# A change to a kernel

A Trainium2 kernel in raw Bass. Each change is traced through the code before it is run; then its result is given, and at the end why.

## The inputs

From the reference program:

~~~python
D_MODEL = 1024
BATCH = 1
SEQ = 512
DEPTH = 2
CHUNK = 64
N_MIXERS = 2
N_A_LAYERS = (DEPTH + 1) // 2
N_B_LAYERS = DEPTH // 2
RMS_EPS = 1e-6
A_HEADS = 16
A_HEAD_DIM = D_MODEL // A_HEADS
A_KV_RANK = D_MODEL // 4
A_IDX_HEADS = 8
A_IDX_DIM = 64
A_TOPK_MAX = 256
A_QBLOCK = 128
A_SPLITS = [A_HEADS * A_HEAD_DIM,
            A_HEADS * A_HEAD_DIM + A_KV_RANK,
            A_HEADS * A_HEAD_DIM + A_KV_RANK + A_IDX_HEADS * A_IDX_DIM,
            A_HEADS * A_HEAD_DIM + A_KV_RANK + A_IDX_HEADS * A_IDX_DIM + A_IDX_DIM]
A_IN_COLS = A_SPLITS[-1] + A_IDX_HEADS
B_K_HEADS = 8
B_V_HEADS = 16
B_HEAD_DIM = 128
B_CONV = 4
B_KEY_WIDTH = B_K_HEADS * B_HEAD_DIM
B_VAL_WIDTH = B_V_HEADS * B_HEAD_DIM
B_CONV_WIDTH = 2 * B_KEY_WIDTH + B_VAL_WIDTH
B_IN_COLS = B_CONV_WIDTH + B_VAL_WIDTH + 2 * B_V_HEADS
P_HEADS = 8
P_N_KEYS = 128
P_N_EXPERTS = P_N_KEYS * P_N_KEYS
P_QUERY_DIM = 256
P_HALF = P_QUERY_DIM // 2
P_TOPK = 16
P_TOKEN_BLOCK = 128
def setup_inputs(seed: int = 0) -> dict:
    key = jax.random.key(seed)
    ks = jax.random.split(key, 20)
    nrm = jax.random.normal
    D = D_MODEL
    dt = jnp.exp(jax.random.uniform(ks[10], (N_B_LAYERS, B_V_HEADS),
                                    minval=float(np.log(1e-3)), maxval=float(np.log(0.1))))
    return {
        "x": nrm(ks[0], (BATCH, SEQ, D), jnp.float32),
        "c": nrm(ks[1], (BATCH, D), jnp.float32),
        "a_w_in": nrm(ks[2], (N_A_LAYERS, D, A_IN_COLS)) * D ** -0.5,
        "a_kv_norm": 1.0 + 0.02 * nrm(ks[3], (N_A_LAYERS, A_KV_RANK)),
        "a_w_uk": nrm(ks[4], (N_A_LAYERS, A_KV_RANK, A_HEADS, A_HEAD_DIM)) * A_KV_RANK ** -0.5,
        "a_w_uv": nrm(ks[5], (N_A_LAYERS, A_KV_RANK, A_HEADS, A_HEAD_DIM)) * A_KV_RANK ** -0.5,
        "a_w_out": nrm(ks[6], (N_A_LAYERS, A_HEADS * A_HEAD_DIM, D)) * (A_HEADS * A_HEAD_DIM) ** -0.5,
        "b_w_in": nrm(ks[7], (N_B_LAYERS, D, B_IN_COLS)) * D ** -0.5,
        "b_conv": nrm(ks[8], (N_B_LAYERS, B_CONV, 1, B_CONV_WIDTH)) * B_CONV ** -0.5,
        "b_a_log": jnp.log(jax.random.uniform(ks[9], (N_B_LAYERS, B_V_HEADS), minval=1.0, maxval=16.0)),
        "b_dt_bias": dt + jnp.log(-jnp.expm1(-dt)),
        "b_out_norm": 1.0 + 0.02 * nrm(ks[11], (N_B_LAYERS, B_HEAD_DIM)),
        "b_w_out": nrm(ks[12], (N_B_LAYERS, B_VAL_WIDTH, D)) * B_VAL_WIDTH ** -0.5,
        "p_w_q": nrm(ks[13], (DEPTH, D, P_HEADS * P_QUERY_DIM)) * D ** -0.5,
        "p_sub_keys": nrm(ks[14], (DEPTH, P_HEADS, 2, P_N_KEYS, P_HALF)) * P_HALF ** -0.5,
        "p_u": nrm(ks[15], (DEPTH, P_N_EXPERTS, D)) * D ** -0.5,
        "p_v": nrm(ks[16], (DEPTH, P_N_EXPERTS, D)),
        "ada_w": nrm(ks[17], (DEPTH, D, 6 * D)) * (0.5 * D ** -0.5),
        "ada_b": 0.02 * nrm(ks[18], (DEPTH, 6 * D)),
        "final_norm": 1.0 + 0.02 * nrm(ks[19], (D,)),
    }
def setup_inputs(seed=0):
    import zlib
    import numpy as np
    out = dict(_drawn_inputs(seed))
    spreads = {}
    factors = {'a_kv_norm': 3.215, 'b_out_norm': 4.607, 'final_norm': 2.833}
    for name, (base, spread) in spreads.items():
        noise = np.random.default_rng([zlib.crc32(name.encode()), seed]).standard_normal(out[name].shape)
        drawn = base * np.exp(spread * noise) if base else spread * noise
        out[name] = __import__('jax').numpy.asarray(drawn.astype(out[name].dtype))
    for name, factor in factors.items():
        out[name] = (out[name] * factor).astype(out[name].dtype)
    return out
~~~

## The kernel

This version passes the check below. Parts that the changes do not touch are left out, as marked.

~~~python
import math
from contextlib import ExitStack, contextmanager
import concourse.bass as bass
from concourse import mybir
from concourse.alu_op_type import AluOpType as ALU
F32 = mybir.dt.float32
F32R = mybir.dt.float32r
BF16 = mybir.dt.bfloat16
U32 = mybir.dt.uint32
I32 = mybir.dt.int32
ACT = mybir.ActivationFunctionType
AX = mybir.AxisListType
ds = bass.ds
P = 128
T = 512
TT = T // P
D = 1024
KD = D // P
EPS = 1e-6
CHUNK = 64
HEADS, HD, RANK = 16, 64, 256
# ... lines 22 to 24 left out
PAIR_STEPS = HEADS // 2 * TT
# ... lines 26 to 30 left out
ADA_ROWS_AT = {10: 6, 11: 7}
ADA_COLUMNS_AT = {4: -1, 5: -1, 6: 0, 7: 0, 8: 6, 9: 7}
LOW_BY_POOL = 8
KEYS_AT = [0, 0, 0, 1, 1, 2, 2, 2]
LAG = 3
HALF = T // 2
# ... lines 37 to 43 stand in the diff
NEG, TAKEN = -1.0e30, -3.0e38
KH, VH, BD = 8, 16, 128
PAIRS = VH // 2
STEPS = VH // 4 * TT
SOLVES = 7
C_BETA = 2 * KH * BD + 2 * VH * BD
HB = 32
PH, NK, TOPK = 8, 128, 16
# ... lines 52 to 118 left out
def hybrid_trunk(nc, x_t, c_t, ada_w, ada_b, a_w_in, a_kv_norm, a_w_uk, a_w_uv, a_w_out, b_w_in, b_conv,
# ... lines 120 to 122 left out
    def sem(name):
        if name not in sems:
            sems[name] = ctx.enter_context(nc.semaphore(name))
        return sems[name]
# ... lines 127 to 130 left out
    with ctx:
        bank = [ctx.enter_context(nc.psum_tensor(f"bank{b}", [P, T], F32)) for b in range(8)]
        psum_full = [sem(f"psum_full{b}") for b in range(8)]
        psum_free = [sem(f"psum_free{b}") for b in range(8)]
        xT = sb("xT", [P, KD, T])
        hT = sb("hT", [P, KD, T])
        rstd = sb("rstd", [P, T])
# ... lines 138 to 140 left out
        ones = sb("ones", [P, P])
# ... lines 142 to 147 left out
        part = ExitStack()
# ... lines 149 to 166 left out
        half_ring = sb("half_ring", [P, 2, KD, HALF], where=stage_)
        stage_.close()
        aw = sb("aw", [P, 2, 2, KD, P], F32R, where=part)
        vA = sb("vA", [P, TT, HEADS * HD], where=part)
        c_in = sb("c_in", [P, KD], where=part)
        cond = sb("cond", [P, KD, 32], where=part)
        adab = sb("adab", [P, 2, 6 * KD], where=part)
        half_part = sb("half_part", [P, HALF], where=part)
# ... lines 175 to 194 left out
        part = ExitStack()
# ... lines 196 to 213 left out
        I = sb("I", [P, TT, PM, TOPK], where=stage_)
# ... lines 215 to 221 left out
        eq = [sb(f"eq{q}", [P, PH, 4, n], where=stage_) for q, n in enumerate(AMONG)]
# ... lines 223 to 249 left out
        part = ExitStack()
# ... lines 251 to 262 left out
        OT = sb("OT", [P, VH, T], where=part)
# ... lines 264 to 307 left out
        S = sb("S", [P, 2, 4, P], where=solve_)
        on = sb("on", [P, 2, 4, P], where=solve_)
# ... lines 310 to 339 left out
                            ("act_loaded0", 16 * (NK // 4)), ("act_loaded1", 16 * (NK // 4)))[x - 2]
            return sem(name), before
        pack_dram = dram("pack_scratch", [VH, P, 5, T])
        def late_chunk(c):
            return (vA[:, :, :].rearrange("p a (b c) -> p (a b) c", c=T),
# ... lines 345 to 350 stand in the diff
            return w_ring[:, m % 2, :, :]
        def out_loaded(m):
            if 2 <= m < 2 + OUT_AHEAD:
                name, before = (("x_loaded", 32), ("small_loaded", 48), ("narrow_loaded", 16), ("ukv_loaded", 32))[m - 2]
                return sem(name), before
            return sem(f"raw_loaded{m % 2}"), None
        def late_loaded(c):
            if c < 2:
                return sem(f"half_loaded{c}"), 16 * (HALVES // 2 + 1)
# ... lines 360 to 369 left out
        marks = {}
        @block.tensor
        def _(pe):
# ... lines 373 to 391 left out
            def narrow_columns(b, rows, width):
                take(b)
                for tt in range(TT):
                    mm = nc.tensor.matmul(bank[b][:, tt * width:(tt + 1) * width], rows[:, tt * P:(tt + 1) * P],
                                          stacked[:, 0:width], start=True, stop=True)
                mm.then_inc(psum_full[b], 1)
            def ada_rows(n):
                s, b = n % 2, ada_bank(n)
                if n in (2, 3):
                    pe.wait_ge(sem(f"half_loaded{s}"), 16)
# ... lines 402 to 404 left out
                for k in range(KD):
                    r = 32 * (k % 4)
                    mm = nc.tensor.matmul(bank[b][r:r + 32, :], cond[:, k, :], ada_slot(n)[:, k, :],
# ... lines 408 to 410 left out
            def ada_columns(n):
                b = 2 + 2 * (n % 2)
                pe.wait_ge(psum_free[b], marks[f"ada{n}"])
                for c in range(4):
                    mm = nc.tensor.matmul(bank[3][:, 4 * n + c:4 * n + c + 1], ada_part[:, n % 2, c * P:(c + 1) * P],
                                          ones[:, 0:1], start=True, stop=True)
                return mm
            def summed_columns(n):
# ... lines 419 to 424 left out
                for c in range(4):
                    mm = nc.tensor.matmul(bank[4][:, 4 * n + c:4 * n + c + 1], part[:, c * P:(c + 1) * P],
                                          ones[:, 0:1], start=True, stop=True)
                return mm
            def norm_added(stage, times):
# ... lines 430 to 432 left out
                for k in order:
# ... lines 434 to 437 left out
                    for tt in range(TT):
                        mm = nc.tensor.matmul(bank[2][:, tt:tt + 1], hT[:, k, tt * P:(tt + 1) * P], ones[:, 0:1],
# ... lines 440 to 443 left out
                for tt in range(TT):
                    mm = nc.tensor.matmul(bank[2][:, tt * P:(tt + 1) * P], rstd[:, tt:tt + 1].to_broadcast([P, P]), ident[:, :],
# ... lines 446 to 458 left out
            def add_square(k):
# ... lines 460 to 462 left out
                mm = nc.tensor.matmul(bank[2][:, :], ones[:, :], hT[:, k, :], start=(k == 0), stop=(k == KD - 1))
# ... lines 464 to 470 left out
            def attention():
# ... lines 472 to 493 left out
                for r in range(2):
                    mm = nc.tensor.matmul(bank[2][:, :], ones[:, :], ckv_sq[:, r, :], start=(r == 0), stop=(r == 1))
# ... lines 496 to 551 left out
                mark("heads")
                base = dict(marks["heads"])
# ... lines 554 to 562 left out
                def turn_probs(m):
                    tt = m % TT
                    for a in range(2):
                        b = 4 + a
                        pe.wait_ge(sem("prob_ready"), 2 * m + a + 1)
                        take(b)
                        for st in range(tt + 1):
                            mm = nc.tensor.transpose(bank[b][:, st * P:(st + 1) * P],
# ... lines 571 to 590 stand in the diff
                        pe.wait_ge(psum_free[4 + a], base[4 + a] + TT * (hp + 1))
                    take(b)
                    for st in range(TT):
                        for a in range(2):
                            r = HD * a
# ... lines 596 to 598 left out
                def out_tile(m, first=0, last=KD):
# ... lines 600 to 603 left out
                    for k in range(first, last):
                        if m == 0:
                            pe.wait_ge(psum_free[6], base[6] + VALUE_STEPS + k + 1)
# ... lines 607 to 612 left out
                for m in range(PAIR_STEPS + LAG + 1):
                    if m < PAIR_STEPS:
                        logits(m)
                    if m == PAIR_STEPS + LAG - 1:
                        mark("attn_out")
                        out_tile(0, 0, KD - 2)
                    if LAG <= m < PAIR_STEPS + LAG:
                        turn_probs(m - LAG)
                    if m >= TT + LAG and (m - LAG) % TT == 0:
                        outputs((m - LAG) // TT - 1)
# ... lines 623 to 634 stand in the diff
            def late_rows():
                for c, b in enumerate(late_bank):
                    loaded, before = late_loaded(c)
                    pe.wait_ge(loaded, before + 16)
                    take(b)
                    for k in range(KD):
                        r = 32 * (k % 4)
                        mm = nc.tensor.matmul(bank[b][r:r + 32, :], cond[:, k, :], late_chunk(c)[:, k, :],
                                              start=(k < 4), stop=(k >= KD - 4))
                    mm.then_inc(psum_full[b], 1)
            def late_columns():
# ... lines 646 to 648 left out
                for c in range(LATE):
                    for q in range(TT):
                        mm = nc.tensor.matmul(bank[6][:, TT * c + q:TT * c + q + 1], rows[:, c, q * P:(q + 1) * P],
                                              ones[:, 0:1], start=True, stop=True)
                mm.then_inc(psum_full[6], 1)
            def peer(l):
# ... lines 655 to 699 left out
                for n, src in enumerate((TS[:, :, :, :].rearrange("p t h k -> p (t h k)"), Ef[:, 0, :], Ef[:, 1, :])):
# ... lines 701 to 754 left out
            def deltanet():
# ... lines 756 to 785 left out
                nc.tensor.matmul(bank[2][:, n:2 * n], ones[:, :], g_all, start=True, stop=True).then_inc(psum_full[2], 1)
                def length(i, q):
                    pe.wait_ge(sem("mixer_squares"), 2 * i + q + 1)
                    take(5 + q)
                    nc.tensor.matmul(bank[5 + q][:, :], ones[:, :], sq[:, q, :], start=True, stop=True
                                     ).then_inc(psum_full[5 + q], 1)
                def decays(i, a):
                    pe.wait_ge(sem("gsel_ready"), i + 1)
                    take(2 + a)
                    for tt in range(TT):
                        mm = nc.tensor.matmul(bank[2 + a][:, tt * P:(tt + 1) * P],
                                              gsel[:, tt, a:a + 1].to_broadcast([P, P]), tri[:, :],
# ... lines 798 to 836 left out
                base = dict(marks["gdn_groups"])
                def solved(m, s, h):
                    f = solve_number(m, s, h)
                    pe.wait_ge(psum_free[5 + f % 3], base[5 + f % 3] + f // 3 + 1)
                def solve(m, s, h):
# ... lines 842 to 849 left out
                    for tt in range(TT):
# ... lines 851 to 853 left out
                        elif s == 1:
                            out, left, right = bank[b][:, c], Pb[:, p, h, tt, :], Ys[:, x, tt, :]
                        elif s == 2:
                            out, left, right = bank[b][0:CHUNK, q], Ys[0:CHUNK, x, tt, 0:CHUNK], Pb[0:CHUNK, p, h, tt, 0:CHUNK]
                        elif s == 3:
                            out, left, right = bank[b][0:CHUNK, q], E2[CHUNK:P, p, h, tt, :], Qs[CHUNK:P, x, tt, CHUNK:P]
                        elif s == 4:
                            out, left, right = bank[b][0:CHUNK, q], T64[:, x, tt, :], Y2[:, x, tt, :]
                        elif s == 5:
# ... lines 863 to 876 left out
                def turn_outputs(n):
                    take(4)
                    pe.wait_ge(psum_free[2 + n % 2], base[2 + n % 2] + n // 2 + 1)
# ... lines 880 to 954 left out
        def _(sp):
# ... lines 956 to 962 left out
            def load_ada(n):
                l, j, s = n // 12, n % 12, n % 2
                if n >= ADA_FIRST + 2:
                    sp.wait_ge(sem("ada_summed"), ada_summed(n - 2))
                elif n >= ADA_FIRST:
                    sp.wait_ge(psum_full[2 + 2 * s], marks[f"ada{n - ADA_FIRST}"])
# ... lines 969 to 976 stand in the diff
            sp.dma_start(c_in[:, :], c_t).then_inc(sem("x_loaded"), 16)
            sp.dma_start(xT[:, :, :], x_t.rearrange("(k p) t -> p k t", p=P)).then_inc(sem("x_loaded"), 16)
            load_ada(0)
            load_ada(1)
            sp.dma_start(adab[:, :, :], ada_b).then_inc(sem("small_loaded"), 16)
# ... lines 982 to 985 left out
            def attention():
# ... lines 987 to 997 left out
                to = slot(0)
                kcols = a_w_in[:, C_KI:C_KI + ID].rearrange("(k p) c -> p k c", p=P)
                sp.dma_start(to[:, :, 0:ID], kcols).then_inc(sem("kidx_half"), 16)
                sp.dma_start(to[:, :, ID:P], kcols).then_inc(sem("raw_loaded0"), 16)
# ... lines 1002 to 1013 left out
                def load_out(m):
# ... lines 1015 to 1017 left out
                    elif m >= 2 + OUT_AHEAD:
# ... lines 1019 to 1021 left out
                sp.wait_ge(psum_full[(KD - 1) % 2], marks["heads"][(KD - 1) % 2])
# ... lines 1023 to 1026 left out
                for n in range(2, HALVES):
# ... lines 1028 to 1033 left out
                sp.wait_ge(psum_full[6], marks["heads"][6] + VALUE_STEPS + KD)
                for c in range(LATE):
                    load_late(c)
            def peer(l):
# ... lines 1038 to 1106 left out
                for n in range(U_LAST):
                    if n + 4 < U_LAST:
                        load_up(n % 4, NK - U_LAST + n + 4)
                    elif n + 4 < U_LAST + 3:
# ... lines 1111 to 1138 left out
            def deltanet():
# ... lines 1140 to 1208 left out
                base = marks["gdn_groups"]
                def after_solve(m, s, h):
                    f = solve_number(m, s, h)
                    sp.wait_ge(psum_full[5 + f % 3], base[5 + f % 3] + f // 3 + 1)
# ... lines 1213 to 1223 left out
                def load_inverses(m):
                    p, k = m % 2, slice(2 * TT * m, 2 * TT * (m + 1))
                    for f, to in enumerate((Pb, PTb)):
                        for u in range(2):
                            for q in range(2):
                                r = u * CHUNK + q * HB
                                sp.dma_start(to[r:r + HB, p, :, :, r:r + HB].rearrange("i a t j -> i (a t) j"),
                                             t_v[f, u, q][:, k, :]).then_inc(sem(f"inv_loaded{p}"), 16)
                def load_kqa(g, tt):
                    n = (g - 1) * TT + tt
                    if g > 0:
                        sp.wait_ge(psum_full[2 + n % 2], base[2 + n % 2] + n // 2 + 1)
# ... lines 1236 to 1270 left out
                for s in range(2):
                    sp.wait_ge(psum_full[s], base[s])
# ... lines 1273 to 1300 left out
        def _(pool):
            nc.gpsimd.memset(cond[:, :, :], 0.0).then_inc(sem("cond_zero"), 1)
            nc.gpsimd.memset(eps[:, :], EPS).then_inc(sem("cond_zero"), 1)
            nc.gpsimd.memset(ones[:, :], 1.0).then_inc(sem("consts"), 1)
            nc.gpsimd.memset(ident[:, :], 0.0).then_inc(sem("pool_zeroed"), 1)
            pool.wait_ge(sem("pool_zeroed"), 1)
            nc.gpsimd.affine_select(out=ident[:, :], in_=ident[:, :], compare_op=ALU.not_equal, fill=1.0, base=0,
                                    pattern=[[-1, P]], channel_multiplier=1).then_inc(sem("consts"), 1)
            nc.gpsimd.iota(iota_i[:, :], [[1, P]], base=0, channel_multiplier=0).then_inc(sem("pool_zeroed"), 1)
# ... lines 1310 to 1323 left out
            def ada_sums(n):
# ... lines 1325 to 1327 left out
                for step, width in enumerate((4, 2, 1)):
                    to = part[:, 0:width, :] if width > 1 else ada_sum(n).unsqueeze(1)
                    if step > 0:
                        pool.wait_ge(sem("ada_summed"), ada_summed(n - 1) + step)
                    nc.gpsimd.tensor_tensor(to, part[:, 0:width, :], part[:, width:2 * width, :], ALU.add
                                            ).then_inc(sem("ada_summed"), 1)
            for i in range(LOW_BY_POOL, 13):
                in_low(i)
            ada_sums(8)
# ... lines 1337 to 1342 stand in the diff
                                        ).then_inc(sem(f"split_done{s}"), 1)
            t = Tally(pool)
            def step(ins):
                ins.then_inc(sem("pool_step"), 1)
                pool.wait_ge(sem("pool_step"), t.turn("pool_step") + 1)
            def peer(l):
                pool.wait_ge(sem("x_ready"), 2 * l + 1)
                off = 0
                for n, a, b, length in runs():
                    if n == 1:
                        ins = nc.gpsimd.iota(iotac_i[:, off:off + length], [[1, length]], base=OFF[a] + b, channel_multiplier=0)
                        off += length
                    else:
                        for r in range(a, a + n):
                            ins = nc.gpsimd.iota(iotac_i[:, off:off + 1], [[1, 1]], base=OFF[r], channel_multiplier=0)
# ... lines 1358 to 1392 left out
            def deltanet():
# ... lines 1394 to 1404 left out
                step(nc.gpsimd.affine_select(out=tri[:, :], in_=tri[:, :], compare_op=ALU.is_ge, fill=0.0, base=0,
                                             pattern=[[1, P]], channel_multiplier=-1))
                step(nc.gpsimd.affine_select(out=strict[:, :], in_=strict[:, :], compare_op=ALU.is_gt, fill=0.0, base=0,
# ... lines 1408 to 1413 left out
                base = marks["gdn_heads"]
                wide = [P, TT, P]
                def column(of, n):
                    return of[:, :, n:n + 1].to_broadcast(wide)
                def select(i):
                    if i > 0:
                        pool.wait_ge(psum_full[2], base[2] + i)
                        pool.wait_ge(psum_full[3], base[3] + i)
                    nc.gpsimd.tensor_copy(gsel[:, :, :], graw[:, :, 2 * i:2 * i + 2]).then_inc(sem("gsel_ready"), 1)
                def betas(i):
                    pool.wait_ge(sem("amat_ready"), 2 * i + 1)
                    for a in range(2):
                        nc.gpsimd.tensor_tensor(BS[:, a, :, :], strict[:, :].unsqueeze(1).to_broadcast(wide),
                                                column(beta, 2 * i + a), ALU.mult).then_inc(sem("BS_ready"), 1)
                def packed(i):
                    pool.wait_ge(sem("ktok_ready"), i + 1)
                    for a in range(2):
                        pool.wait_ge(sem(f"pack_stored{a}"), 16 * i + 16)
                        for f, by in ((1, bege), (2, ekd)):
                            nc.gpsimd.tensor_tensor(pack[:, a, f, :].rearrange("p (t c) -> p t c", c=P), ktok[:, :, :],
                                                    column(by, 2 * i + a), ALU.mult).then_inc(sem("pack_ready"), 1)
                        nc.gpsimd.tensor_tensor(pack[:, a, 3, :], cy[:, i % 2, 0, :], eG[:, a, :], ALU.mult
# ... lines 1436 to 1438 left out
                        nc.gpsimd.tensor_tensor(at, at, tri[:, :].unsqueeze(1).to_broadcast(wide), ALU.mult
# ... lines 1440 to 1468 left out
            def add_squares(n, times):
                for k in range(1, KD - 1):
                    pool.wait_ge(sem("squares"), KD * n + k + 1)
                    nc.gpsimd.tensor_tensor(hT[:, 0, :], hT[:, 0, :], hT[:, k, :], ALU.add
# ... lines 1473 to 1482 left out
        def _(act):
# ... lines 1484 to 1506 left out
            def norm(stage, gain=None, l=0, sh=0, sc=0, split=None, x_block=None, prelude=None, ahead=None):
# ... lines 1508 to 1516 left out
                nc.scalar.activation(rstd[:, 0:n], bank[2][:, 0:n], ACT.Sqrt, scale=1.0 / D, bias=eps[:, 0:1]
# ... lines 1518 to 1546 left out
            def attention():
# ... lines 1548 to 1561 left out
                nc.scalar.activation(rstd[:, :], bank[2][:, :], ACT.Sqrt, scale=1.0 / RANK, bias=eps[:, 0:1]
# ... lines 1563 to 1576 left out
                def ada_scaled(n):
                    act.wait_ge(sem(f"ada_loaded{n % 2}"), 16 * (n // 2))
                    for k in range(KD):
                        nc.scalar.activation(ada_slot(n)[:, k, :], ada_slot(n)[:, k, :], ACT.Copy, scale=cond[:, k, 0:1]
# ... lines 1581 to 1602 left out
                sync("heads")
# ... lines 1604 to 1625 left out
                def out_high(m):
                    s = m % 2
                    loaded, before = out_loaded(m)
                    act.wait_ge(loaded, 16 + (t.turn(f"raw{s}") * 16 if before is None else before))
                    if m >= 2:
                        act.wait_ge(psum_full[s], marks["attn_out"][s] + m // 2)
                    nc.scalar.activation(aw[:, s, 0, :, :], out_raw(m), ACT.Copy).then_inc(sem(f"high_done{s}"), 1)
                for m in range(PAIR_STEPS + LAG + 1):
                    if LAG <= m < PAIR_STEPS + LAG:
                        turned(m - LAG)
                    if m < PAIR_STEPS:
                        exponentials(m)
                    if m >= TT + LAG and (m - LAG) % TT == 0:
                        hp = (m - LAG) // TT - 1
                        full(6)
# ... lines 1641 to 1650 stand in the diff
                sync(f"router{l}")
                used0 = {s: marks[f"router{l}"].get(s, 0) - t.n.get(f"raw{s}", 0) for s in range(4)}
                def high(s, used=None):
                    n = t.turn(f"raw{s}")
                    act.wait_ge(sem(f"raw_loaded{s}"), n * 16 + 16)
                    if used is None:
# ... lines 1657 to 1663 left out
            def peer(l, high):
# ... lines 1665 to 1668 left out
                if l == 0:
                    for c, b in enumerate(late_bank):
# ... lines 1671 to 1701 left out
                for n, dst in enumerate((gT[:, :], iT[:, 0, P:], iT[:, 1, P:])):
# ... lines 1703 to 1730 left out
                for s in range(4):
                    base = l * (NK // 4 + (1 if s < 2 else 0))
                    t.n[f"w_high{s}"] = base
                    t.n[f"down{s}"] = base + (1 if s < 2 else 0)
# ... lines 1735 to 1761 left out
            def head_high(n):
# ... lines 1763 to 1766 left out
                elif 4 <= n < 4 * KH:
# ... lines 1768 to 1773 left out
            def deltanet():
# ... lines 1775 to 1902 left out
                base = marks["gdn_groups"]
# ... lines 1904 to 1911 left out
                def output_high(g, first=0, last=TT):
                    act.wait_ge(psum_free[4], base[4] + TT * g + last)
# ... lines 1914 to 1937 left out
            nc.scalar.activation(cond[:, :, 0:1], c_in[:, :].unsqueeze(2), ACT.Silu).then_inc(sem("columns_ready"), 1)
# ... lines 1939 to 1955 left out
        def _(dve):
# ... lines 1957 to 1966 left out
            def modulations(b, nth, first, last, scales):
# ... lines 1968 to 1971 left out
                step(nc.vector.tensor_tensor(flat[:, first:last], bank[b][:, first:last], added[:, first:last], ALU.add))
                for c in scales:
                    ins = nc.vector.scalar_tensor_tensor(flat[:, c:c + KD], bank[b][:, c:c + KD], 1.0, added[:, c:c + KD],
                                                         ALU.add, ALU.add)
# ... lines 1976 to 1978 left out
            def norm(stage, nth, to=None, between=None):
                sync(stage)
                dve.wait_ge(psum_free[2], t.turn(2) + 1)
                if nth == 0:
                    step(nc.vector.reciprocal(rstd[:, :], rstd[:, :]))
                else:
                    nc.vector.reciprocal(rstd[:, 0:TT], rstd[:, 0:TT]).then_inc(sem("columns_ready"), 1)
                    full(2)
                inverse = rstd[:, :] if nth == 0 else bank[2][:, :]
                def low_of_input(k):
                    dve.wait_ge(sem("hx_high"), KD * nth + k + 1)
                    nc.vector.tensor_tensor(to[:, 1, k, :], hT[:, k, :], to[:, 0, k, :].bitcast(F32), ALU.subtract
                                            ).then_inc(sem("hx_ready"), 1)
                behind = KD if between else 2
                for k in range(KD):
                    nc.vector.tensor_tensor(hT[:, k, :], xT[:, k, :], inverse, ALU.mult).then_inc(sem("hn_ready"), 1)
                    if to is not None and k >= behind:
# ... lines 1996 to 2001 left out
                if to is not None:
                    for k in range(KD - behind, KD):
                        low_of_input(k)
            def attention():
# ... lines 2006 to 2011 left out
                def ada_product(n, first, last):
                    to = ada_sum(n)
                    for k in range(first, last):
                        if k == 0:
                            dve.wait_ge(sem(f"ada_loaded{n % 2}"), 16 * (n // 2))
                            ins = nc.vector.tensor_scalar(to, ada_slot(n)[:, k, :], cond[:, k, 0:1], None, ALU.mult)
                        else:
                            dve.wait_ge(sem("ada_summed"), KD * (n - ADA_FIRST) + k)
                            ins = nc.vector.scalar_tensor_tensor(to, ada_slot(n)[:, k, :], cond[:, k, 0:1], to, ALU.mult, ALU.add)
# ... lines 2021 to 2027 left out
                step(nc.vector.reciprocal(rstd[:, :], rstd[:, :]))
                dve.wait_ge(sem("small_loaded"), 48)
                for r in range(2):
                    ins = nc.vector.scalar_tensor_tensor(ckvT[:, r, :], ckvT[:, r, :], kvn[:, r:r + 1], rstd[:, :],
                                                         ALU.mult, ALU.mult)
# ... lines 2033 to 2047 left out
                for n in range(TT * IH):
# ... lines 2049 to 2059 left out
                    if h == 0:
                        ins = nc.vector.tensor_scalar(score[:, tt, 0:N], relu[:, n % 2, 0:N], w, None, ALU.mult)
                    else:
                        ins = nc.vector.scalar_tensor_tensor(score[:, tt, 0:N], relu[:, n % 2, 0:N], w, score[:, tt, 0:N],
                                                             ALU.mult, ALU.add)
# ... lines 2065 to 2078 left out
                for tt in range(1, TT):
                    N = (tt + 1) * P
                    ins = nc.vector.tensor_scalar(maskb[:, tt, 0:N], score[:, tt, 0:N], TAKEN / 2, NEG, ALU.is_gt, ALU.mult)
                step(ins)
                sync("heads")
                dve.wait_ge(sem("pool_zeroed"), 5)
                def maxima(m):
# ... lines 2086 to 2089 left out
                    for a in range(2):
# ... lines 2091 to 2093 left out
                        nc.vector.tensor_tensor_reduce(lg[:, b, 0:N], bank[b][:, 0:N], maskb[:, tt, 0:N], 1.0, TAKEN,
                                                       ALU.add, ALU.max, mx[:, s + a:s + a + 1]).then_inc(psum_free[b], 1)
                    for a in range(2):
                        dve.wait_ge(psum_free[2 * (m % 2) + a], t.now(2 * (m % 2) + a))
                    nc.vector.tensor_scalar(nmx[:, s:s + 2], mx[:, s:s + 2], -(HD ** -0.5), None, ALU.mult
                                            ).then_inc(sem("nmx_ready"), 1)
                def normalise(m):
# ... lines 2101 to 2105 left out
                    for a in range(2):
                        nc.vector.tensor_scalar(prob[:, s + a, 0:N], prob[:, s + a, 0:N], rinv[:, s + a:s + a + 1], None,
                                                ALU.mult).then_inc(sem("prob_ready"), 1)
# ... lines 2109 to 2112 left out
                for m in range(PAIR_STEPS + 1):
                    if m < PAIR_STEPS:
                        maxima(m)
                    if m >= 1:
                        normalise(m - 1)
                    if m == 2:
                        modulations(4, marks["heads"][4], 2 * KD, 6 * KD, (SC_F,))
# ... lines 2120 to 2126 stand in the diff
                dve.wait_ge(sem("mods_ready"), 3)
                for c in (SC_M, SC_F):
                    ins = nc.vector.tensor_scalar(mods[:, 1, c:c + KD], mods[:, 1, c:c + KD], 1.0, None, ALU.add)
                ins.then_inc(sem("mods_ready"), 1)
                sync("attn_out")
                for m in range(KD):
                    s = m % 2
                    full(s)
                    nc.vector.scalar_tensor_tensor(xT[:, m, :], bank[s][:, :], mods[:, 0, G_M + m:G_M + m + 1], xT[:, m, :],
                                                   ALU.mult, ALU.add).then_inc(psum_free[s], 1)
# ... lines 2137 to 2145 left out
            def peer(l):
                sync(f"router{l}")
                if l == 0:
                    dve.wait_ge(psum_full[6], marks["router0"].get(6, 0) + 2)
                    nc.vector.tensor_tensor(mods[:, 1, 0:G_M], bank[6][:, 0:G_M], mods[:, 1, 0:G_M], ALU.add
                                            ).then_inc(psum_free[6], 1)
                with t.loop(PM // 4, {4: 2, 5: 2, "dve_step": 16}) as i:
                    for m in range(4):
# ... lines 2154 to 2172 left out
                        nc.vector.tensor_copy(V[:, :, ds(i * 4 + m, 1), :], val[:, s, :, :].unsqueeze(2))
                        nc.vector.tensor_copy(I[:, :, ds(i * 4 + m, 1), :], idx[:, s, :, :].unsqueeze(2)
# ... lines 2175 to 2177 left out
                step(nc.vector.tensor_scalar(firsts, firsts, float(NK), None, ALU.mult))
                def candidates(out, lists):
                    one = lists[:, :, :, :].rearrange("p t (h q) k -> p (t h) q k", q=2)
                    off = 0
                    for a in range(TOPK // 2):
                        n = ROWS[a]
                        nc.vector.tensor_tensor(out[:, :, off:off + n], one[:, :, 0, a:a + 1].to_broadcast([P, TT * PH, n]),
                                                one[:, :, 1, 0:n], ALU.add)
                        off += n
                    return nc.vector.tensor_tensor(out[:, :, off:NC_], one[:, :, 0, TOPK // 2:TOPK],
                                                   one[:, :, 1, 0:1].to_broadcast([P, TT * PH, TOPK // 2]), ALU.add)
# ... lines 2189 to 2196 left out
                def codes():
                    one = I[:, :, :, :].rearrange("p t (h q) k -> p (t h) q k", q=2)
                    off = 0
                    for n, a, b, length in runs():
                        if n == 1:
                            ins = nc.vector.tensor_tensor(code[:, :, off:off + length],
                                                          one[:, :, 0, a:a + 1].to_broadcast([P, TT * PH, length]),
                                                          one[:, :, 1, b:b + length], ALU.add)
                            off += length
                        else:
                            ins = nc.vector.tensor_tensor(code[:, :, off:off + n], one[:, :, 0, a:a + n],
                                                          one[:, :, 1, 0:1].to_broadcast([P, TT * PH, n]), ALU.add)
# ... lines 2209 to 2213 left out
                def choices(i):
# ... lines 2215 to 2234 left out
                    nc.vector.tensor_copy(TS[:, ds(i, 1), :, :], topv[:, :, :].unsqueeze(1))
                    step(nc.vector.tensor_copy(posf[:, :, :], topp[:, :, :]))
                    for q, n in enumerate(AMONG):
                        ins = nc.vector.tensor_tensor(eq[q][:, :, :, :],
                                                      posf[:, :, 4 * q:4 * q + 4].unsqueeze(3).to_broadcast([P, PH, 4, n]),
                                                      iotac[:, 0:n].unsqueeze(1).unsqueeze(1).to_broadcast([P, PH, 4, n]),
# ... lines 2241 to 2243 left out
                    for q, n in enumerate(AMONG):
                        ins = nc.vector.tensor_tensor(eq[q][:, :, :, :], eq[q][:, :, :, :],
                                                      code[:, ds(i * PH, PH), 0:n].unsqueeze(2).to_broadcast([P, PH, 4, n]),
                                                      ALU.mult)
                    step(ins)
                    low_ahead(3, i * 2 + (UNHELPED + 1))
                    for q in range(len(AMONG)):
                        ins = nc.vector.tensor_reduce(E[:, ds(i, 1), :, 4 * q:4 * q + 4].rearrange("p a h k -> p (a h) k"),
                                                      eq[q][:, :, :, :], AX.X, ALU.add)
                    step(ins)
                choices(0)
                step(nc.vector.tensor_scalar(erow[:, :], E[:, 0, :, :].rearrange("p h k -> p (h k)"), float(l * NK * NK), None,
                                             ALU.add))
# ... lines 2257 to 2260 left out
                step(nc.vector.tensor_copy(tsum[:, :].unsqueeze(2), lists[:, :, 0:1]))
                nc.vector.tensor_tensor(lists, lists, tsum[:, :].unsqueeze(2).to_broadcast([P, TT * PH, TOPK]),
# ... lines 2263 to 2268 left out
                def dot(r, out):
                    dve.wait_ge(sem(f"row_loaded{r}"), t.turn(f"row{r}") * 16 + 16)
                    nc.vector.scalar_tensor_tensor(rows[:, r, :], rows[:, r, :], 1.0, xtok[:, :], ALU.mult, ALU.mult,
# ... lines 2272 to 2281 left out
                step(nc.vector.tensor_reduce(tsum[:, :], lists, AX.X, ALU.add))
                step(nc.vector.reciprocal(tsum[:, :], tsum[:, :]))
                nc.vector.tensor_tensor(lists, lists, tsum[:, :].unsqueeze(2).to_broadcast([P, TT * PH, TOPK]), ALU.mult
# ... lines 2285 to 2290 left out
                def one_hots(a, first):
                    dve.wait_ge(psum_full[6 + a], t.turn(6 + a))
                    four = [P, 2, 4, P]
                    nc.vector.tensor_tensor(oh[:, a, :, :, :], iota[:, :].unsqueeze(1).unsqueeze(1).to_broadcast(four),
                                            iT[:, :, ds(first, 4)].unsqueeze(3).to_broadcast(four), ALU.is_equal
# ... lines 2296 to 2313 left out
                step(nc.vector.tensor_tensor(gtok[:, :], gtok[:, :], dots[:, :], ALU.mult))
                sync(f"down{l}")
                def gate(s, par):
                    dve.wait_ge(sem(f"act_loaded{s}"), t.turn(f"act{s}") * 16 + 16)
                    dve.wait_ge(sem("w_ready"), t.now("gated") + 1)
                    nc.vector.tensor_tensor(wp[:, s % 2, :].rearrange("p (b t) -> p b t", t=GB),
                                            ua[:, s, :].rearrange("p (b t) -> p b t", t=GB), gg[:, par, :, s, :],
                                            ALU.mult).then_inc(sem("gated"), 1)
# ... lines 2322 to 2346 left out
                for j in range(KD):
                    full(j)
                    nc.vector.scalar_tensor_tensor(xT[:, j, :], bank[j][:, :], mods[:, l, G_F + j:G_F + j + 1], xT[:, j, :],
                                                   ALU.mult, ALU.add).then_inc(psum_free[j], 1)
            def deltanet():
# ... lines 2352 to 2370 left out
                nc.vector.tensor_tensor(gtmp[:, 0, :, :], ba[:, :, VH:2 * VH], dtb[:, :].unsqueeze(1).to_broadcast(rows),
                                        ALU.add).then_inc(psum_free[7], 1)
# ... lines 2373 to 2377 left out
                nc.vector.scalar_tensor_tensor(graw, gtmp[:, 1, :, :], -1.0, alog[:, :].unsqueeze(1).to_broadcast(rows),
                                               ALU.mult, ALU.mult).then_inc(sem("gdn_from_dve"), 1)
# ... lines 2380 to 2388 left out
                nc.vector.tensor_tensor(bege, beta, eg, ALU.mult).then_inc(sem("gdn_from_dve"), 1)
# ... lines 2390 to 2397 left out
                def normalise(i):
# ... lines 2399 to 2404 left out
                    nc.vector.tensor_tensor(k, k, rn[:, 1, :], ALU.mult).then_inc(sem("qk_ready"), 1)
                def decayed(i):
# ... lines 2407 to 2409 left out
                    for a in range(2):
# ... lines 2411 to 2413 left out
                        nc.vector.tensor_tensor(flat(amat[:, a, :, :]), flat(amat[:, a, :, :]), flat(BS[:, a, :, :]),
                                                ALU.mult).then_inc(sem("amat_ready"), 1)
# ... lines 2416 to 2495 left out
                def gated_outputs(n):
                    g, tt = n // TT, n % TT
                    full(4)
                    to = OT[:, 4 * g:4 * g + 4, tt * P:(tt + 1) * P]
                    nc.vector.scalar_tensor_tensor(to, bank[4][:, :].rearrange("p (a c) -> p a c", c=P), onorm[:, 0:1], to,
                                                   ALU.mult, ALU.mult).then_inc(psum_free[4], 1)
# ... lines 2502 to 2505 left out
                for n in range(STEPS):
# ... lines 2507 to 2514 left out
                    if tt < TT - 1:
# ... lines 2516 to 2518 left out
                        for a in range(4):
                            to, added = S[:, (n + 1) % 2, a, :], bank[1][:, a * P:(a + 1) * P]
# ... lines 2521 to 2548 left out
                for m in range(KD):
# ... lines 2550 to 2552 left out
                    nc.vector.scalar_tensor_tensor(xT[:, m, :], bank[m % 2][:, :], mods[:, 1, G_M + m:G_M + m + 1], xT[:, m, :],
                                                   ALU.mult, ALU.add).then_inc(psum_free[m % 2], 1)
# ... lines 2555 to 2612 left out
~~~

## The check

Each version is built for the chip and then run in the instruction-level simulator with its race detector on. The run must end, and the outputs must be finite and agree with the reference within bounds. A version can fail by a data race, a semaphore race, a deadlock, NaN or inf, wrong values, a read of memory that it has not written, or a refusal by the build. The simulator fills memory that was never written with NaN and refuses most reads of bytes that still belong to an earlier tile.

## Change 1, to the kernel above

~~~diff
--- before.py
+++ after.py
@@ -37,7 +37,8 @@
 LATE = 2 * D // T
 HALVES = 4 * D // HALF
 VALUE_STEPS = KD // 2
-HALF_AT = [VALUE_STEPS + m for m in range(3 * HALVES // 2) if m % 3 < 2]
+ROWS_AT = [VALUE_STEPS + 3 * m for m in range(HALVES // 2)]
+SUMMED_AT = [2 * VALUE_STEPS + 7 * m // 2 for m in range(HALVES // 2)]
 OUT_AHEAD = 4
 C_Q, C_KV, C_QI, C_KI = 0, HEADS * HD, HEADS * HD + RANK, HEADS * HD + RANK + IH * ID
 C_WI = C_KI + ID
@@ -345,6 +346,9 @@
                     probT[:, 0, :, :, :].rearrange("p a t c -> p (a t) c"),
                     probT[:, 1, :, :, :].rearrange("p a t c -> p (a t) c"), prob[:, :, :])[c]
         late_bank = (3, 4, 5, 2)
+        def half_sum(n):
+            q = n // 2 % 2 * HALF
+            return rstd[:, q:q + HALF]
         def out_raw(m):
             if 2 <= m < 2 + OUT_AHEAD:
                 return wide[:, 2 * m - 4:2 * m - 2, :].rearrange("p a (b c) -> p (a b) c", c=P)
@@ -571,20 +575,25 @@
                                                      prob[:, 2 * (m % 4) + a, st * P:(st + 1) * P], ident[:, :])
                         mm.then_inc(psum_full[b], 1)
                 def half_rows(n):
-                    pe.wait_ge(sem(f"half_loaded{n % 2}"), 16 * (n // 2 + 2))
+                    pe.wait_ge(sem("half_loaded0"), 16 * (n // 2 + 2))
                     take(7)
                     for k in range(KD):
                         r = 32 * (k % 4)
-                        mm = nc.tensor.matmul(bank[7][r:r + 32, 0:HALF], cond[:, k, :], half_ring[:, n % 2, k, :],
+                        mm = nc.tensor.matmul(bank[7][r:r + 32, 0:HALF], cond[:, k, :], half_ring[:, 0, k, :],
                                               start=(k < 4), stop=(k >= KD - 4))
                     mm.then_inc(psum_full[7], 1)
                 def half_columns(n):
-                    pe.wait_ge(psum_free[7], base[7] + VALUE_STEPS + n + 1)
+                    if n % 2:
+                        pe.wait_ge(sem("half_summed"), 4 * (n // 2) + 4)
+                    else:
+                        pe.wait_ge(psum_free[7], base[7] + VALUE_STEPS + n // 2 + 1)
+                    part = half_sum(n) if n % 2 else half_part
                     for c in range(2):
                         col = HALF + 2 * D // P + 2 * n + c
-                        mm = nc.tensor.matmul(bank[7][:, col:col + 1], half_part[:, c * P:(c + 1) * P], ones[:, 0:1],
+                        mm = nc.tensor.matmul(bank[7][:, col:col + 1], part[:, c * P:(c + 1) * P], ones[:, 0:1],
                                               start=True, stop=True)
-                    return mm
+                    if n % 2:
+                        mm.then_inc(sem("halves_turned"), 1)
                 def outputs(hp):
                     b = 6
                     for a in range(2):
@@ -623,12 +632,12 @@
                     if m < VALUE_STEPS:
                         values_tile(2 * m)
                         values_tile(2 * m + 1)
-                    if m - 1 in HALF_AT:
-                        mm = half_columns(HALF_AT.index(m - 1))
-                        if m - 1 == HALF_AT[-1]:
-                            mm.then_inc(sem("halves_turned"), 1)
-                    if m in HALF_AT:
-                        half_rows(HALF_AT.index(m))
+                    if m - 1 in ROWS_AT:
+                        half_columns(2 * ROWS_AT.index(m - 1))
+                    if m in SUMMED_AT:
+                        half_columns(2 * SUMMED_AT.index(m) + 1)
+                    if m in ROWS_AT:
+                        half_rows(2 * ROWS_AT.index(m))
                 out_tile(0, KD - 2, KD)
                 for m in range(1, KD):
                     out_tile(m)
@@ -969,8 +978,10 @@
                 sp.dma_start(ada_slot(n), ada_w[l, :, j * T:(j + 1) * T].rearrange("(k p) c -> p k c", p=P)
                              ).then_inc(sem(f"half_loaded{s}" if n in (2, 3) else f"ada_loaded{s}"), 16)
             def load_half(n):
-                if n >= 2:
-                    sp.wait_ge(psum_full[7], marks["heads"][7] + VALUE_STEPS + n - 1)
+                if n >= 2 and n % 2:
+                    sp.wait_ge(sem("half_summed"), 4 * (n // 2))
+                elif n >= 2:
+                    sp.wait_ge(psum_full[7], marks["heads"][7] + VALUE_STEPS + n // 2)
                 sp.dma_start(half_ring[:, n % 2, :, :],
                              ada_w[1, :, 2 * D + n * HALF:2 * D + (n + 1) * HALF].rearrange("(k p) c -> p k c", p=P)
                              ).then_inc(sem(f"half_loaded{n % 2}"), 16)
@@ -1337,6 +1348,20 @@
             in_low(13)
             ada_sums(9)
             in_low(14)
+            def half_sums(n):
+                pool.wait_ge(sem("half_loaded1"), 16 * (n // 2 + 2))
+                part = half_ring[:, 1, :, :]
+                nc.gpsimd.tensor_tensor(part, part, cond[:, :, 0:1].to_broadcast([P, KD, HALF]), ALU.mult
+                                        ).then_inc(sem("half_summed"), 1)
+                for step, width in enumerate((4, 2, 1)):
+                    pool.wait_ge(sem("half_summed"), 4 * (n // 2) + step + 1)
+                    if width == 1 and n > 3:
+                        pool.wait_ge(sem("halves_turned"), n // 2 - 1)
+                    to = part[:, 0:width, :] if width > 1 else half_sum(n).unsqueeze(1)
+                    nc.gpsimd.tensor_tensor(to, part[:, 0:width, :], part[:, width:2 * width, :], ALU.add
+                                            ).then_inc(sem("half_summed"), 1)
+            for n in range(1, HALVES, 2):
+                half_sums(n)
             for s in range(2):
                 pool.wait_ge(sem(f"high_done{s}"), marks["attn_out"][f"split{s}"] + 1)
                 nc.gpsimd.tensor_tensor(aw[:, s, 1, :, :], w_ring[:, s, :, :], aw[:, s, 0, :, :].bitcast(F32), ALU.subtract
@@ -1641,10 +1666,13 @@
                         nc.scalar.activation(o_hi[:, hp, :], bank[6][:, :], ACT.Copy).then_inc(sem("ao_high"), 1)
                     for j in (2 * m, 2 * m + 1) if m < VALUE_STEPS else ():
                         evac(6 + j % 2, vA[:, j // 2, (j % 2) * T:(j % 2 + 1) * T])
-                    if m in HALF_AT:
+                    if m in ROWS_AT:
                         evac(7, half_part[:, :], bank[7][:, 0:HALF])
-                    if m in (HALF_AT[-1] + 2, HALF_AT[-1] + 4):
-                        out_high((m - HALF_AT[-1]) // 2 - 1)
+                    if m == ROWS_AT[-1] + 3:
+                        out_high(0)
+                    if m == PAIR_STEPS + LAG - 1:
+                        act.wait_ge(sem("half_summed"), 4 * (HALVES // 2))
+                        out_high(1)
                 for m in range(2, KD):
                     out_high(m)
             def first_splits(l):
@@ -2120,7 +2148,7 @@
                     if m >= TT + LAG + 1 and (m - LAG - 1) % TT == 0:
                         output_low((m - LAG - 1) // TT - 1)
                 output_low(KD - 1)
-                dve.wait_ge(sem("halves_turned"), 1)
+                dve.wait_ge(sem("halves_turned"), HALVES // 2)
                 nc.vector.tensor_copy(mods[:, 1, 0:G_M], adab[:, 1, 0:G_M])
                 nc.vector.tensor_tensor(mods[:, 1, G_M:], bank[7][:, HALF + G_M:HALF + 6 * KD], adab[:, 1, G_M:], ALU.add
                                         ).then_inc(sem("mods_ready"), 1)
~~~

### Trace

1. Hunks in diff order.
- Constants: `HALF_AT` is replaced by `ROWS_AT` and `SUMMED_AT`.
- `half_sum(n)`: a view of `rstd`, columns 0:256 or 256:512.
- PE: `half_rows` uses only slot 0 of `half_ring` and `half_loaded0`. `half_columns` takes its source by parity, writes bank 7 and increments `halves_turned` for odd n.
- PE loop: a new placement of rows and columns.
- SP `load_half`: odd n waits `half_summed`, even n waits `psum_full[7]` with n // 2.
- Pool: `half_sums` reads and writes `half_ring` slot 1, reads `cond`, writes `rstd`, and uses `half_loaded1`, `half_summed` and `halves_turned`.
- ACT: evacuation at `ROWS_AT`, `out_high(0)` at one place, and `out_high(1)` later behind `half_summed`.
- DVE: waits `halves_turned` for `HALVES // 2`.

2. Numbers. `HALVES` = 4*1024/256 = 16, `VALUE_STEPS` = 4, `PAIR_STEPS` = 32, and the loop runs m = 0..35. `ROWS_AT` = 4, 7, 10, 13, 16, 19, 22, 25. `SUMMED_AT` = 8 + 7m//2 = 8, 11, 15, 18, 22, 25, 29, 32. The values are distinct, so `.index` is exact, and all lie inside the loop. Even halves 0..14 and odd halves 1..15 are each handled once.

3. Load counts. `half_loaded0` and `half_loaded1` each hold 16 from ada 2 and 3, so half n raises its semaphore to 16*(n//2 + 2): n = 0 or 1 gives 32, n = 8 or 9 gives 96, n = 14 or 15 gives 144. PE and Pool wait for these values. `late_loaded` expects 16*(8+1) = 144 before the late chunk, so that constant still agrees.

4. Can slot 0 be overwritten early? For n = 2, SP waits `psum_full[7]` at heads + 4 + 1, which is the rows matmul of half 0 after four value tiles in bank 7. For n = 14 it waits heads + 4 + 7, the rows of half 12. Each wait names the last reader, because bank 7 now gets one full per even half.

5. Can slot 1 be overwritten early? n = 3 waits `half_summed` 4, n = 15 waits 28. Each `half_sums` gives one product and three adds, four increments. The fourth is on the last add, the last reader of slot 1. Closed by `4 * (n // 2)`.

6. Pool by hand, n = 1. It waits `half_loaded1` 32, multiplies [P, 8, 256] by the broadcast `cond` column 0 (count 1), waits 1, adds 4+4 (count 2), waits 2, adds 2+2 (count 3), waits 3, adds 1+1 into `rstd[:, 0:256]` viewed as [P, 1, 256] (count 4). For n = 9 the base is 16 and the waits are 17, 18, 19. Every dependent Pool pair has a wait, as the Trainium skill's GPSIMD page asks where consecutive instructions share data. All operands are SBUF, so Pool's lack of PSUM access does not matter.

7. Reuse of the `rstd` halves. n = 1, 5, 9, 13 use columns 0:256, n = 3, 7, 11, 15 the rest. n = 5 overwrites what half 1 left, and waits `halves_turned` 5//2 - 1 = 1, the increment on `half_columns(1)`. n = 15 waits 6, after `half_columns(11)`. n = 1 and 3 need none. The increment sits on the last of two matmuls, and the TensorE page says matmuls complete in program order, so the first has also read.

8. Does anything else hold `rstd` then? Printed users before the heads are ACT's Sqrt over bank 2, DVE's reciprocal, and the `ckvT` multiply. Pool's first write follows the half 1 load. SP waits `psum_full[(KD - 1) % 2]` at `marks["heads"]` ahead of the loop over n from 2; the lines between, which should issue halves 0 and 1, are left out. On that reading the load follows PE work up to the heads mark, part of which consumes `ckvT`. The exact PE instructions are left out, so this rests on the mark. No printed line reads `rstd` between the heads and the next norm. The next norm's Sqrt writes `rstd` after a bank 2 result that PE issues after m = 32, and PE by then has passed `half_summed` 32.

9. Values. The rows path sums over the 128 rows of `half_part`. The new path forms sum over k of w times c per partition, then the same ones matmul sums over partitions. Both give the same projection in fp32. `cond` column 0 is the silu column, as `ada_product` uses it. The columns written are 272 + 2n + c, for n = 0..15 giving 272..303, which is what DVE reads at `HALF + G_M:HALF + 6 * KD` with `G_M` = 16.

10. Could a bank 7 column write meet ACT's read of bank 7? At each m the even columns come first and wait `psum_free[7]` at base + 4 + n//2 + 1, the evacuation of that half. Odd columns follow, then new rows. At m = 8 rows of m = 7 are already evacuated by the even wait at m = 8. At m = 22 and 25 the previous rows (19, 22) were closed at 20 and 23, and the odd columns precede the new rows, whose completion ACT needs. At 32 the wait of m = 26 closes it. So no evacuation is in progress. A start clears bits and not data, per the PSUM page, and no accumulation group is open then.

11. DVE's final read waits `halves_turned` 8, given at m = 32, after the even columns of half 14 at m = 26. All 32 columns are written and PE order covers them.

12. `half_part` reuse: the evacuation at m = 7 waits for rows(2), issued after `half_columns(0)` at m = 5. Closed.

13. Memory under `aw`. `half_ring` is 2*8*256*4 = 16384 bytes per partition, freed by `stage_.close()`, and `aw` of 2*2*8*128*4 = 16384 bytes is allocated next, then `vA`. `vA` holds values from m = 0 while `half_ring` is live, so `half_ring` should coincide with `aw`, slot for slot (8192 each). Can `out_high(0)` at m = 28 hit slot 1, which Pool still sums? It writes `aw[:, 0, 0]`, inside slot 0, whose last reader (rows of half 14) ACT saw full at m = 25. `out_high(1)` writes slot 1 and waits `half_summed` 32, the last add of half 15. Pool's own split writes to `aw` come after `half_sums` in program order and after `high_done{s}`. The separate guard closes it.

14. Deadlock? PE at m = 32 needs `half_summed` 32. That needs the half 15 load, which needs `half_summed` 28 and SP past half 14, needing rows(12) at m = 22, plus `halves_turned` 6 at m = 25. All lie earlier on PE. At m = 34 `out_tile(0)` needs the split of slot 0, from ACT at 28 and Pool after half 15. ACT's `out_high(1)` at 34 follows `turned(31)`, which needs PE's `turn_probs(31)` after that `out_tile`, whose needs do not include slot 1. Slot 1's split is needed by `out_tile(1)` after the loop. Some waits inside `load_out` are left out; none printed closes a cycle.

15. Late chunk semaphores: SP waits `psum_full[6]` at heads + 4 + 8, the outputs at m = 35, after PE passed `half_summed` 32, so the increment to 160 cannot mix with Pool's wait for 144.

16. Weighing. No fault was found. The riskiest access is ACT's write of `aw` over the ring that Pool still uses, closed by `act.wait_ge(sem("half_summed"), 4 * (HALVES // 2))`; next is the borrowed `rstd`, closed by the `halves_turned` wait and resting on the heads mark for its first write. The forecast is a pass, with the residual risk in unprinted users of `rstd` and in the SP lines between loads.

Verdict before the run: it passes the check (chance of passing: 83 in 100).

### Result

The version passed the check. It also gave the right result on a Trainium2 chip.

## Why change 1 passed

A near version failed with a data race:

~~~text
RaceCondition: Single-core race (core 0)
WRITE(aw) without proper synchronization with prior op WRITE(half_ring) that updates half_loaded1 to 144, but this WRITE only waited on half_loaded1 >= 128. The prior op is SDMA packets on HWDGE queue of SP (qSPDynamicHW) engines 0,1,2,3,4,5,6,7,8,9,10,11,12,13,14,15 (#53 on engine 0).
Prior Instruction I-7515 :  SP DMACopy wait:S[half_summed]>=28 out=[dt.float32@half_ring_set+2048:[[4096, 128], [256, 8], [1, 256]]] in=[dt.float32@ada_w_set+6297344:[[6144, 128], [786432, 8], [1, 256]]] queue=qSPDynamicHW mode=Copy oob_is_err=True cce_op=AluOpType.bypass single_packet=False ant_dge_precooked=True  update:S[half_loaded1]+=16
[cut]
~~~

From that version to this one:

~~~diff
--- before.py
+++ after.py
@@ -1669,6 +1669,9 @@
                     if m in ROWS_AT:
                         evac(7, half_part[:, :], bank[7][:, 0:HALF])
-                    if m in (ROWS_AT[-1] + 3, ROWS_AT[-1] + 5):
-                        out_high((m - ROWS_AT[-1] - 1) // 2 - 1)
+                    if m == ROWS_AT[-1] + 3:
+                        out_high(0)
+                    if m == PAIR_STEPS + LAG - 1:
+                        act.wait_ge(sem("half_summed"), 4 * (HALVES // 2))
+                        out_high(1)
                 for m in range(2, KD):
                     out_high(m)
~~~

The likeliest break is ACT's second early split. `half_ring` and `aw` share bytes, as the near version's message shows. `out_high(1)` writes slot 1, where SP still loads odd halves and Pool sums them in place.

The near version ran it at m = 25 + 5 = 30. By then PE had turned half 13 at m = 29, which implies `half_loaded1` 16*(6 + 2) = 128. Half 15 is turned only at m = 32. The message says exactly this: the write to `aw` had waited on `half_loaded1` >= 128, while the load raising it to 144 was unordered. That load waits `half_summed` >= 28 = 4*7 and starts at element 2048 = 8*256, so it is half 15 into slot 1.

This version moves the split to m = 34 behind `act.wait_ge(sem("half_summed"), 4 * (HALVES // 2))`. The value 32 comes from the last add of half 15, which follows Pool's wait for 144, so both the load and Pool's accesses are finished. Slot 0 needs no such wait: its last load is consumed by the rows of half 14, whose bank 7 result ACT evacuates at m = 25, before `out_high(0)` at m = 28.

The deciding rule is in the message and code: an engine's write over reused bytes must be ordered after the earlier DMA's completion, which its full semaphore count proves. The Trainium skill's DMA page also makes that count the proof that data landed.

The trace in hindsight. The forecast was right. Step 13 decided it: it placed `half_ring` under `aw` slot for slot and closed slot 1 with the wait for `half_summed` 32. No step's conclusion is false, but two statements are loose: the list of printed `rstd` users in step 8 omits the first norm's `hT` multiply, which reads `rstd` through `inverse`, and step 6 widens the rule it cites, which asks for a wait only where another core wrote the partitions. Steps 8 and 13 leaned on unprinted lines: the SP loads of halves 0 and 1, other users of `rstd`, and the exact placement of the buffers. The near run settles that the two buffers overlap at slot 1, and the pass settles for the checker that the borrowed `rstd` and the unprinted waits of step 14 cause no race or deadlock. Step 14's order of ACT's `turned(31)` before `out_high(1)` likely orders slot 1 a second time, but that function's waits are left out.

To carry over. When one slot of a ring gets a new consumer on another engine, recheck each later writer of the bytes beneath that slot: it needs a wait that covers the last load and the new consumer's last access, not the pace of the old one.
